# A change to a kernel

A Trainium2 kernel in raw Bass. Each change is traced through the code before it is run; then its result is given, and at the end why.

## The inputs

From the reference program:

~~~python
D_MODEL = 1024
BATCH = 1
SEQ = 256
DEPTH = 1
HEAD_DIM = 64
SB_HEADS = (D_MODEL // 2) // HEAD_DIM
DIFF_HEADS = (D_MODEL // 2) // (2 * HEAD_DIM)
SB_WIDTH = SB_HEADS * HEAD_DIM
DIFF_WIDTH = DIFF_HEADS * 2 * HEAD_DIM
MIX_WIDTH = SB_WIDTH + DIFF_WIDTH
IN_WIDTH = 3 * MIX_WIDTH
D_FF = -(-8 * D_MODEL // (3 * 256)) * 256
Q_BLOCK = 128
ROPE_THETA = 10000.0
NORM_EPS = 1e-6
SUBLN_EPS = 1e-5
DEPTH_2 = 2
N_Q_HEADS = 8
N_KV_HEADS = 2
Q_PER_KV = N_Q_HEADS // N_KV_HEADS
WINDOW = 128
ATTN_BLOCK = 128
ATTN_Q_WIDTH = N_Q_HEADS * HEAD_DIM
ATTN_KV_WIDTH = N_KV_HEADS * HEAD_DIM
N_RET_HEADS = 8
RET_KEY_DIM = 32
RET_VAL_DIM = 64
RET_CHUNK = 128
RET_QK_WIDTH = N_RET_HEADS * RET_KEY_DIM
RET_V_WIDTH = N_RET_HEADS * RET_VAL_DIM
D_FF_DENSE = 2816
N_EXPERTS = 8
TOP_K = 2
D_FF_EXPERT = 1408
N_DENSE_LAYERS = (DEPTH_2 + 1) // 2
N_MOE_LAYERS = DEPTH_2 // 2
IN_WIDTH_2 = sum(IN_SIZES)
DEEPNORM_ALPHA = (2 * DEPTH_2) ** 0.25
DEEPNORM_BETA = (8 * DEPTH_2) ** -0.25
def setup_inputs(seed=0):
    out = dict(first_inputs(seed))
    for name, value in second_inputs(seed + 1).items():
        if name != "x":
            out[name + "_2"] = value
    return out
def setup_inputs(seed=0):
    import zlib
    import numpy as np
    out = dict(_drawn_inputs(seed))
    spreads = {}
    factors = {'diff_q_norm_g': 4.317,
     'diff_k_norm_g': 5.42,
     'lambda_q1': 55.884,
     'lambda_k2': 2.822,
     'diff_subln_g': 4.792,
     'ffn_norm_g': 4.291,
     'ln_emb_g_2': 2.692,
     'ln_emb_b_2': 2.697,
     'b_gate_2': 52.355,
     'sink_logits_2': 61.75,
     'decay_fwd_2': 21.896,
     'decay_bwd_2': 22.016,
     'w_o_attn_2': 2.729,
     'router_b_2': 52.558}
    for name, (base, spread) in spreads.items():
        noise = np.random.default_rng([zlib.crc32(name.encode()), seed]).standard_normal(out[name].shape)
        drawn = base * np.exp(spread * noise) if base else spread * noise
        out[name] = jnp.asarray(drawn.astype(out[name].dtype))
    for name, factor in factors.items():
        out[name] = (out[name] * factor).astype(out[name].dtype)
    return out
~~~

## The kernel

This version passes the check below. Parts that the changes do not touch are left out, as marked.

~~~python
import math
from contextlib import ExitStack
import numpy as np
import concourse.bass as bass
from concourse import mybir
F32 = mybir.dt.float32
F32R = mybir.dt.float32r
U32 = mybir.dt.uint32
ALU = mybir.AluOpType
ACT = mybir.ActivationFunctionType
AX = mybir.AxisListType
P = 128
T = 256
TT = T // P
D = 1024
KT = D // P
F_DENSE = 2816
F_EXPERT = 1408
EXPERTS = 8
# ... lines 20 to 22 left out
FT_DENSE = F_DENSE // P
FT_EXPERT = F_EXPERT // P
RING = 3
UNIT = 2048
# ... lines 27 to 30 left out
ALPHA = 4 ** 0.25
# ... lines 32 to 34 left out
U_MIX = [U_FFN1 + 33, U_FFN1 + 33 + 27 + 33]
# ... lines 36 to 39 left out
EXPERT_UNITS = [(kind, c, half) for c in range(3) for kind in "GU" for half in range(2)] + \
    [("D", c, part) for part in range(3) for c in range(2)]
PER_EXPERT = len(EXPERT_UNITS)
RAW_MOE = 2 * RING
W_MOE = RING + 1
FT = F_EXPERT // P
def unit_width(m):
    kind, c, part = EXPERT_UNITS[m % PER_EXPERT]
# ... lines 48 to 57 left out
ORDER1 = [("unit", 0), ("unit", 1), ("sb_z", 0), ("unit", 2), ("unit", 3), ("unit", 4), ("sb_cum", 0),
          ("unit", 5), ("unit", 6), ("sb_pv", 0), ("sb_z", 1), ("unit", 7), ("unit", 8),
          ("sb_cum", 1), ("rot", 0), ("unit", 9), ("sb_pv", 1), ("rot", 1), ("unit", 10), ("unit", 11), ("d_t", 0), ("d_s", 0),
# ... lines 61 to 69 stand in the diff
          ("unit", 17), ("ret_norm", 0), ("ret_s", 6), ("ret_pv", 5), ("ret_s", 7), ("unit", 18), ("ret_pv", 6),
# ... lines 71 to 76 stand in the diff
    c = np.arange(P, dtype=np.float32)[None, :]
# ... lines 78 to 103 left out
def two_blocks(nc, A, const_dram, out):
    with ExitStack() as ctx:
# ... lines 106 to 110 left out
        w_hi = sb("w_hi", [P, RING, UNIT], F32R)
        w_lo = sb("w_lo", [P, RING, UNIT], F32R)
        xt_hi = sb("xt_hi", [P, KT, T], F32R)
        xt_lo = sb("xt_lo", [P, KT, T], F32R)
        mt_hi = sb("mt_hi", [P, KT, T], F32R)
        mt_lo = sb("mt_lo", [P, KT, T], F32R)
        h_hi_t = sb("h_hi_t", [P, 2, T], F32R)
        h_lo_t = sb("h_lo_t", [P, 2, T], F32R)
        zeros = sb("zeros", [P, 512], F32R)
        x = sb("x", [P, TT, D])
        gb = sb("gb", [P, 2, D])
        const = sb("const", list(CONST_TABLE.shape))
        small = sb("small", [P, 768])
        scr_at = nc.sbuf_base + (-nc.sbuf_base) % 32
        scr = sb("scr", [P, 16896])
        ps = ctx.enter_context(nc.psum_tensor("ps", [P, 8, 512], F32))
# ... lines 127 to 147 left out
        normed = area(14848, TT, D)
# ... lines 149 to 160 left out
        y_hi = over("y_hi", scr_at, 10240 + 2 * FT * P, 1024)
        y_lo = over("y_lo", scr_at, 11264 + 2 * FT * P, 1024)
        silu_m = area(15872, 512)
        hid_m = const[:, 512:1024]
        pick_now = [h_hi_t[:, 0, :], h_lo_t[:, 0, :]]
# ... lines 166 to 177 left out
        qaT, kaT, va = area(0, 4, T), area(1024, 2, T), area(1536, TT, P)
        qrT, krT, vr = area(1792, 2, T), area(2304, 2, T), area(2816, TT, 512)
        sg = area(3840, 2, TT, 512)
        gates = area(5888, TT, 2048)
        decay = area(9984, 8, 2, T)
# ... lines 183 to 191 left out
        mv = tiny(24, 4).rearrange("p (t s) -> p t s", t=TT)
        ms = tiny(28, 2)
        rstd = tiny(30, 2)
        ss = tiny(32, 32)
# ... lines 196 to 227 left out
        hi_ready, lo_ready, unit_used = sem("hi_ready"), sem("lo_ready"), sem("unit_used")
        evacuated = [sem("evacuated0"), sem("evacuated1")]
        silu_ready, hid_ready, hid_hi = sem("silu_ready"), sem("hid_ready"), sem("hid_hi")
        acc_done = sem("acc_done")
        silued, hid_rows, hid_turned = sem("silued"), sem("hid_rows"), sem("hid_turned")
        hid_hi_m, hid_pair = sem("hid_hi_m"), sem("hid_pair")
# ... lines 234 to 239 left out
        gb_landed, gb_used = sem("gb_landed"), sem("gb_used")
        var_ready, rstd_ready = sem("var_ready"), sem("rstd_ready")
        rows_ready, rows_turned, xt_hi_ready, xt_ready = sem("rows_ready"), sem("rows_turned"), sem("xt_hi_ready"), sem("xt_ready")
        zeroed = sem("zeroed")
        stored = sem("stored")
        S = {}
        def ev(name):
            if name not in S:
                S[name] = sem(name)
            return S[name]
# ... lines 250 to 257 left out
        def wait_evacuated(eng, q):
            eng.wait_ge(evacuated[q % 2], q // 2 + 1)
# ... lines 260 to 264 left out
        def _(sp):
# ... lines 266 to 285 left out
            def load_square(u, w, c):
                v = k_major(w)
                load(u, u % RING, v[:, 0:4, c:c + 256], v[:, 4:8, c:c + 256])
            def load_wide(u, w, c, k=0):
                v = k_major(w)
                load(u, u % RING, v[:, k:k + 2, c:c + 512], v[:, k + 2:k + 4, c:c + 512])
# ... lines 292 to 298 left out
            for n, (_, c) in list(enumerate(IN1))[1:]:
                load_square(U_IN1 + n, A["w_in"][0], c)
            for n in range(4):
# ... lines 302 to 311 stand in the diff
                    load_wide(U_MIX[l] + 21 + n, A["w_o_ret_2"][l], n * 512)
                for n in range(4):
                    load_wide(U_MIX[l] + 23 + n, A["w_out_2"][l], n // 2 * 512, n % 2 * 4)
                if l == 0:
                    load_ffn(U_FFN2, A["ffn_w1_2"][0], A["ffn_w3_2"][0], A["ffn_w2_2"][0])
            def load_moe(m, e):
                kind, c, part = EXPERT_UNITS[m % PER_EXPERT]
# ... lines 319 to 332 left out
                dst = raw_moe[m % RAW_MOE][:, 0:rows * width].rearrange("p (k n) -> p k n", n=width)
# ... lines 334 to 348 left out
                        load_spill(k + 1)
# ... lines 350 to 358 stand in the diff
                return v.rearrange("(a n) -> a n", a=1).partition_broadcast(P) if len(v.shape) == 1 else v.partition_broadcast(P)
            norms = [(A["attn_norm_g"][0], None), (A["ffn_norm_g"][0], None),
# ... lines 361 to 373 left out
            pool.wait_ge(unit_used, 2)
            for i, name in enumerate(("lambda_q1", "lambda_k1", "lambda_q2", "lambda_k2")):
                pool.dma_start(lam4[:, i, :], row(A[name][0], 64)).then_inc(small1_landed, 16)
            pool.dma_start(gq[:, 0, :], row(A["diff_q_norm_g"][0], 64)).then_inc(small1_landed, 16)
            pool.dma_start(gq[:, 1, :], row(A["diff_k_norm_g"][0], 64)).then_inc(small1_landed, 16)
            pool.dma_start(gsub, row(A["diff_subln_g"][0], P)).then_inc(small1_landed, 16)
# ... lines 380 to 386 stand in the diff
                load_norm(3 + 2 * l)
                if l == 0:
                    pool.dma_start(rw_raw[:, :].rearrange("p (k n) -> p k n", n=8), k_major(A["router_w_2"][0])).then_inc(ev("router_landed"), 16)
                    pool.dma_start(rb, row(A["router_b_2"][0], 8)).then_inc(ev("router_landed"), 16)
                for n in range(4):
# ... lines 392 to 394 left out
                    pool.dma_start(b_row, row(A["b_gate_2"][l, n * 512:(n + 1) * 512], 512)).then_inc(ev("b_row"), 16)
# ... lines 396 to 402 stand in the diff
            load_norm(6)
# ... lines 404 to 411 left out
        def _(act):
# ... lines 413 to 427 left out
            def take_turned(n, t, half):
                act.wait_ge(rows_turned, 4 * n + 2 * t + half + 1)
                A_(xt_hi[:, 4 * half:4 * half + 4, t * P:(t + 1) * P],
                   ps[:, 2 + 2 * t + half, :].rearrange("p (k s) -> p k s", k=4), ACT.Copy).then_inc(xt_hi_ready, 1)
            def norm(n, turned=True):
                fetch_table(ACT.Sqrt)
# ... lines 434 to 441 stand in the diff
                act.wait_ge(var_ready, 1)
                A_(rstd[:, 0:1], ms[:, 0:1], ACT.Sqrt).then_inc(rstd_ready, 1)
                act.wait_ge(x_landed[1], 16)
                A_(normed[:, 1, :], x[:, 1, :], ACT.Square, accum_out=ss[:, 0:1]).then_inc(ev("second_squared"), 1)
                act.wait_ge(ev("first_half"), 16)
                A_(w_hi[:, 0, 0:1024], raw[:, 0, 0:1024], ACT.Copy).then_inc(ev("first_hi"), 1)
# ... lines 448 to 526 left out
            def ffn_pair(u, s0, h, count):
                for j in range(2):
                    act.wait_ge(unit_used, u + j + 1)
                    A_(silu_t[:, j, :], ps[:, (s0[1] + j) % 2, 0:T], ACT.Silu).then_inc(silu_ready, 1)
                    act.wait_ge(hid_ready, h + j + 1)
                    A_(h_hi_t[:, j, :], hid[:, j, :], ACT.Copy).then_inc(hid_hi, 1)
                    split_hi(u + j + RING, (s0[0] + j) % RING, count[j])
                split_hi(u + 2 + RING, (s0[0] + 2) % RING, count[2])
# ... lines 535 to 542 left out
            def mixer(l):
                U, Q = U_MIX[l], Q_MIX[l]
                def evac_wide(n):
                    done = [evacuated[(Q + n - 1 + t) % 2] for t in range(TT)]
                    for t in range(TT):
# ... lines 548 to 577 stand in the diff
# ... lines 578 to 581 left out
                def log_decay(_):
# ... lines 583 to 713 left out
        def _(dve):
            link = Chain(dve, dve_step)
            TTo, TS, STT, CP = nc.vector.tensor_tensor, nc.vector.tensor_scalar, nc.vector.scalar_tensor_tensor, nc.vector.tensor_copy
            def split_lo(u, slot):
                dve.wait_ge(hi_ready, u + 1)
                TTo(w_lo[:, slot, :], raw[:, slot, :], w_hi[:, slot, :].bitcast(F32), ALU.subtract).then_inc(lo_ready, 1)
# ... lines 720 to 722 left out
            def low_of(dst_lo, dst_hi, bank, wait_for, count, done):
                dve.wait_ge(wait_for, count)
# ... lines 725 to 732 stand in the diff
                        last = part_stats(t, c)
                    link(last)
                    link(nc.vector.bn_aggr(mv[:, t, :], stats[:, t, :, :]))
                    if rms:
                        link(TTo(ms[:, t:t + 1], mv[:, t, 0:1], mv[:, t, 0:1], ALU.mult))
# ... lines 738 to 763 stand in the diff
                TS(ss[:, 0:groups], ss[:, 0:groups], 1.0 / width, eps, ALU.mult, ALU.add).then_inc(ev("group_var"), 1)
# ... lines 765 to 768 left out
            def take_low(t, half):
                dve.wait_ge(xt_hi_ready, 2 * t + half + 1)
# ... lines 771 to 773 left out
            def first_norm():
# ... lines 775 to 779 left out
                TS(ms[:, 0:1], ms[:, 0:1], mv[:, 0, 1:2], RMS_EPS, ALU.add, ALU.add).then_inc(var_ready, 1)
                dve.wait_ge(gb_landed, 16)
                dve.wait_ge(x_landed[1], 16)
                for t in range(TT):
                    if t:
                        dve.wait_ge(ev("second_squared"), 1)
# ... lines 786 to 799 stand in the diff
# ... lines 800 to 918 left out
            def ffn_pair(u, s0, h, last=False):
                for j in range(2):
                    bank = (s0[1] + j) % 2
                    dve.wait_ge(silu_ready, h + j + 1)
                    up = ps[:, bank, T:2 * T]
                    TTo(hid[:, j, :], up, silu_t[:, j, :], ALU.mult).then_inc(hid_ready, 1)
                    dve.wait_ge(hid_hi, h + j + 1)
                    TTo(h_lo_t[:, j, :], hid[:, j, :], h_hi_t[:, j, :].bitcast(F32), ALU.subtract).then_inc(evacuated[bank], 1)
                    split_lo(u + j + RING, (s0[0] + j) % RING)
                if not last:
# ... lines 929 to 935 stand in the diff
            def ffn(u0, q0, h0):
                pairs = FT_DENSE // 2
# ... lines 938 to 943 left out
            def mixer(l):
                U, Q = U_MIX[l], Q_MIX[l]
                def unit(n):
                    if n in (12, 14, 16, 18):
                        c = (n - 12) // 2
                        dve.wait_ge(ev("b_row"), 16 * (4 * l + c + 1))
                        for t in range(TT):
# ... lines 951 to 957 stand in the diff
                def log_decay(_):
                    dve.wait_ge(ev("lg_exp"), l + 1)
                    TS(lg_t[:, 2, :], lg_t[:, 1, :], 1.0, None, ALU.add).then_inc(ev("lg_one"), 1)
# ... lines 961 to 968 left out
                def decays(n):
                    dve.wait_ge(ev("decay_exp"), 4 * l + (n + 1) % 4 + 1)
                    on = table("ahead_on").rearrange("p (d i) -> p d i", d=2)
                    two = decay[:, 2 * n:2 * n + 2]
# ... lines 973 to 1087 left out
            norm(4, ready=add_acc(1, ALPHA), after=U_MIX[1] - 1)
            dve.wait_ge(ev("router_hi"), 1)
            TTo(rw_lo[:, :], rw_raw[:, :], rw_hi[:, :].bitcast(F32), ALU.subtract).then_inc(ev("router_split"), 1)
            norm(5, begun=1, ready=mixer(1), after=U_MOE - 1)
            dve.wait_ge(xt_ready, 4 * 6)
            CP(ms[:, 0:1], ms[:, 1:2]).then_inc(ev("routing"), 1)
            dve.wait_ge(ev("logit_turned"), 1)
            link(TTo(logit, ps[:, 3, 32:48].rearrange("p (t n) -> p t n", t=TT), rb.unsqueeze(1).to_broadcast([P, TT, 8]), ALU.add))
            for t in range(TT):
                last = nc.vector.max(top8[:, t, :], logit[:, t, :])
# ... lines 1098 to 1131 left out
            def split_moe(m):
                if m >= PER_EXPERT * PASSES:
                    return
                s, width = m % W_MOE, unit_width(m)
# ... lines 1136 to 1141 left out
            def find_spills():
                link(TS(spill_tmp[:, 0, :], count_f, SLOTS + 0.5, None, ALU.is_gt))
                link(CP(spill_tmp[:, 1, :], spill_tmp[:, 0, :]))
                a, b = 1, 2
                for step in (1, 2, 4):
                    CP(spill_tmp[:, b, 0:step], spill_tmp[:, a, 0:step])
                    link(TTo(spill_tmp[:, b, step:], spill_tmp[:, a, step:], spill_tmp[:, a, 0:EXPERTS - step], ALU.add))
# ... lines 1149 to 1154 stand in the diff
                    last = CP(spill_in[:, t, 2, :], gate8[:, 0, t, :])
                link(last)
                for t in range(TT):
                    last = TTo(spill_of[:, t], spill_in[:, t].unsqueeze(2).to_broadcast([P, 3, SPILLS, EXPERTS]),
                               spill_on.unsqueeze(1).to_broadcast([P, 3, SPILLS, EXPERTS]), ALU.mult)
                link(last)
                link(nc.vector.tensor_reduce(spill_qty, spill_of, AX.X, ALU.add))
                TTo(spill_of[:, 0, 0], spill_on, count_f.unsqueeze(1).to_broadcast([P, SPILLS, EXPERTS]), ALU.mult)
                link(TTo(spill_of[:, 0, 1], spill_on, table("slot")[:, 0:EXPERTS].unsqueeze(1).to_broadcast([P, SPILLS, EXPERTS]), ALU.mult))
                link(nc.vector.tensor_reduce(spill_two, spill_of[:, 0, 0:2], AX.X, ALU.add))
                CP(spill[:, :], spill_two.rearrange("p a k -> p (a k)")).then_inc(ev("spill_ready"), 1)
            def pick_spills():
                for t in range(TT):
                    CP(spill_told[:, t, :, 0], table("token")[:, t:t + 1].to_broadcast([P, SPILLS]))
                    CP(spill_told[:, t, :, 1], spill_qty[:, t, 2, :])
                    for k in range(SPILLS):
                        last = TS(spill_pick[:, t, k, :], table("slot")[:, 0:P], spill_qty[:, t, 0, k:k + 1], spill_qty[:, t, 1, k:k + 1],
                                  ALU.is_equal, ALU.mult)
                last.then_inc(ev("spill_picks"), 1)
# ... lines 1174 to 1177 left out
            def expert(e):
# ... lines 1179 to 1201 left out
                split_moe(m + 8)
# ... lines 1203 to 1209 stand in the diff
                    take_rows(e + 1, 0, 2)
                gate_up(1)
# ... lines 1212 to 1220 stand in the diff
                split_moe(m + 15)
# ... lines 1222 to 1233 left out
            for half in range(2):
                take_rows(0, half, 2 + half)
            for e in range(EXPERTS):
                expert(e)
            def spilled(k):
# ... lines 1239 to 1250 stand in the diff
        @block.tensor
        def _(pe):
            MM, TR = nc.tensor.matmul, nc.tensor.transpose
            def product(dst, a_hi, a_lo, b_hi, b_lo, start, stop):
                MM(dst, a_hi, b_hi, start=start, stop=False)
                MM(dst, a_hi, b_lo, start=False, stop=False)
                return MM(dst, a_lo, b_hi, start=False, stop=stop)
            def weights_still(s, col, dst, xh=xt_hi, xl=xt_lo, step=256, fresh=None):
                for k in range(KT):
                    if fresh is not None and k % 4 == 0:
                        pe.wait_ge(xt_ready, 4 * fresh + 3 + k // 4 if fresh else 2 + k // 2)
                    if fresh == 0 and k == 4:
                        pe.wait_ge(lo_ready, 1)
                    w = slice(k * step + col, k * step + col + P)
                    last = product(dst, w_hi[:, s, w], w_lo[:, s, w], xh[:, k, :], xl[:, k, :], k == 0, k == KT - 1)
                return last
            def tokens_still(s, t, dst, xh=xt_hi, xl=xt_lo, k0=0, nk=KT, step=256, col=0, width=256, start=True, stop=True):
                for k in range(nk):
                    w = slice(k * step + col, k * step + col + width)
                    tok = slice(t * P, (t + 1) * P)
                    last = product(dst, xh[:, k0 + k, tok], xl[:, k0 + k, tok], w_hi[:, s, w], w_lo[:, s, w], start and k == 0, stop and k == nk - 1)
                return last
            def begin(u, q):
                pe.wait_ge(lo_ready, u + 1)
                if q >= 2:
# ... lines 1276 to 1283 stand in the diff
            def turn_four(src, done):
                for k in range(4):
                    for t in range(TT):
                        last = TR(ps[:, 2 + k // 2, k % 2 * T + t * P:k % 2 * T + (t + 1) * P], src[:, t, k * P:(k + 1) * P], ident)
                    if k % 2:
                        last.then_inc(done, 1)
            pe.wait_ge(ev("ident_landed"), 16)
            turn_rows(0, normed)
            def unit1(n):
# ... lines 1293 to 1297 left out
                for c in range(2):
                    dst = ps[:, n % 2, c * 256:(c + 1) * 256]
# ... lines 1300 to 1387 left out
            def wo(n):
# ... lines 1389 to 1392 left out
                for t in range(TT):
                    for k in range(KT // 2 if n < 2 else 0, KT):
                        w = slice(k * 256, k * 256 + 256)
                        tok, s = slice(t * P, (t + 1) * P), u % RING
# ... lines 1397 to 1400 left out
                last.then_inc(unit_used, 1)
            tasks = {"unit": unit1, "sb_z": sb_z, "sb_cum": sb_cum, "sb_pv": sb_pv, "rot": lambda n: None, "d_t": d_t,
                     "d_s": d_s, "d_p": lambda n: None, "d_x": d_x, "d_pv": d_pv, "d_rows": lambda n: None, "d_norm": d_norm,
# ... lines 1404 to 1410 stand in the diff
                    pe.wait_ge(evacuated[bank], half_q[j])
                    weights_still(s, 0, ps[:, bank, 0:T], step=P, fresh=fresh if j == 0 else None)
                    for k in range(KT):
# ... lines 1414 to 1481 stand in the diff
                    for i in range(4):
# ... lines 1483 to 1487 left out
                def gqa_t(g):
# ... lines 1489 to 1494 left out
                def gqa_pv(g):
# ... lines 1496 to 1503 left out
                def gqa_out(_):
                    pe.wait_ge(ev("attn_rows"), l + 1)
# ... lines 1506 to 1512 stand in the diff
                    else:
# ... lines 1514 to 1516 left out
                        last = MM(ps[:, 2 + h % 2, k * T:(k + 1) * T], krT[r, h // 4, k * P:(k + 1) * P], qrT[r, h // 4, :], start=True, stop=True)
# ... lines 1518 to 1524 stand in the diff
                    pe.wait_ge(ev("r_weights"), n + 1)
                    e = slice(h * 64, h * 64 + 64)
# ... lines 1527 to 1566 left out
# ... lines 1567 to 1573 stand in the diff
                         "gqa_rows": nothing, "gqa_out": gqa_out, "ret_s": ret_s, "ret_pv": ret_pv, "sigmoid": nothing,
# ... lines 1575 to 1611 left out
            def turn_gathered(e, half, bank):
                place, count = rows_place(e)
                pe.wait_ge(rows_gathered[place], 16 * count)
                for k in range(4):
# ... lines 1616 to 1628 stand in the diff
                more = e + 1 < PASSES
                xh, xl = ([v[:, k * P:(k + 1) * P] for k in range(KT)] for v in (xg_hi[e % 2], xg_lo[e % 2]))
                def rows(p):
                    kind, c, half = EXPERT_UNITS[p]
# ... lines 1633 to 1662 left out
                def down(p):
                    _, c, part = EXPERT_UNITS[p]
                    s = (e * PER_EXPERT + p) % W_MOE
                    first, n = DOWN_TILES[part]
                    pe.wait_ge(lo_ready, u + p + 1)
                    pe.wait_ge(hid_pair, 3 * e + part + 1)
                    if c and part == 0:
                        pe.wait_ge(hid_rows, 3 * e + 3)
                    for j in range(n):
                        at = (first + j) * P
                        w = slice(j * 512, (j + 1) * 512)
                        last = product(ps[:, 3 - 2 * c, :], h_hi_m[:, at:at + P], h_lo_m[:, at:at + P], wh_moe[s][:, w], wl_moe[s][:, w],
                                       part == 0 and j == 0, part == 2 and j == n - 1)
                    last.then_inc(unit_used, 1)
# ... lines 1677 to 1684 left out
# ... lines 1685 to 1696 stand in the diff
# ... lines 1697 to 1704 left out
                if more:
                    pe.wait_ge(hid_pair, 3 * e + 2)
# ... lines 1707 to 1709 left out
                down(14)
                down(15)
# ... lines 1712 to 1722 stand in the diff
# ... lines 1723 to 1728 left out
            def spilled(k):
                n = pe.value_load(spill[0:1, k:k + 1], min_val=0, max_val=T)
                with pe.If(n > SLOTS):
                    expert(EXPERTS + k)
                    if k + 1 < SPILLS:
# ... lines 1734 to 1742 stand in the diff
# ... lines 1743 to 1760 left out
~~~

## The check

Each version is built for the chip and then run in the instruction-level simulator with its race detector on. The run must end, and the outputs must be finite and agree with the reference within bounds. A version can fail by a data race, a semaphore race, a deadlock, NaN or inf, wrong values, a read of memory that it has not written, or a refusal by the build. The simulator fills memory that was never written with NaN and refuses most reads of bytes that still belong to an earlier tile. The race detector takes semaphore waits and drains, with what follows from them, as order. Queue order serves between TensorE's matmuls and transposes, except in the row-tile case below; on another engine it does not order a compute instruction's write after an earlier compute instruction's read, whatever the distance. It also counts as data races, when nothing orders them, two engines on one PSUM bank and 32-partition quadrant, reads included; two matmuls from different row tiles of one tiling mode into one bank and quadrant; and two Pool instructions in which different Q7 cores both read or both write the same 16 partitions, the cores being counted from each operand's start partition. A wait on an engine's compute instruction covers its earlier compute instructions. Most reads of SBUF or PSUM bytes last written under another tensor's name are refused, padding included.

## Change 1, to the kernel above

~~~diff
--- before.py
+++ after.py
@@ -61,9 +61,9 @@
           ("d_s", 1), ("wo_half", 0), ("d_p", 0), ("d_x", 0), ("d_p", 1), ("d_pv", 0), ("d_x", 1), ("d_pv", 1),
           ("d_rows", 0), ("wo_half", 1), ("d_norm", 0),
           ("wo", 0), ("wo", 1), ("wo", 2), ("wo", 3)]
-ORDER2 = [("unit", 0), ("unit", 1), ("log_decay", 0), ("unit", 2), ("gqa_s", 0), ("unit", 3), ("unit", 4),
-          ("gqa_t", 0), ("unit", 5), ("decay", 3), ("unit", 6), ("gqa_s", 1), ("gqa_pv", 0), ("unit", 7), ("unit", 8),
-          ("gqa_t", 1), ("unit", 9), ("unit", 10), ("gqa_pv", 1), ("gqa_rows", 0), ("unit", 11), ("gqa_out", 0),
+ORDER2 = [("unit", 0), ("unit", 1), ("unit", 2), ("unit", 3), ("log_decay", 0), ("unit", 4), ("gqa_s", 0), ("unit", 5),
+          ("decay", 3), ("unit", 6), ("gqa_t", 0), ("unit", 7), ("gqa_s", 1), ("gqa_pv", 0), ("unit", 8), ("unit", 9),
+          ("gqa_t", 1), ("unit", 10), ("gqa_pv", 1), ("gqa_rows", 0), ("unit", 11), ("gqa_out", 0),
           ("decay", 0), ("unit", 12), ("ret_s", 0), ("decay", 1), ("ret_s", 1), ("unit", 13), ("ret_pv", 0), ("ret_s", 2),
           ("decay", 2), ("unit", 14), ("ret_pv", 1), ("ret_s", 3), ("unit", 15), ("ret_pv", 2), ("ret_s", 4),
           ("sigmoid", 0), ("ret_pv", 3), ("ret_mean", 0), ("unit", 16), ("ret_var", 0), ("ret_s", 5), ("ret_pv", 4),
@@ -71,6 +71,8 @@
           ("sigmoid", 1), ("ret_pv", 7), ("ret_mean", 1), ("ret_t", 0), ("ret_var", 1), ("ret_norm", 1), ("ya", 0), ("ya", 1),
           ("ya_out", 0), ("ret_t", 1), ("next", 19), ("ya_out", 1), ("next", 20), ("yr", 0), ("next", 21), ("yr", 1),
           ("merge", 0), ("merge", 1), ("next", 22), ("out", 0), ("out", 1), ("out", 2), ("out", 3)]
+MIX_COLS = [1792, 1792, 0, 256, 512, 768, 1024, 1280, 1280] + [2304 + (n - 9) // 2 * 512 for n in range(9, 19)]
+PAIRS = [0, 7, 9, 11, 13, 15, 17, 23, 25]
 CONSTS = {}
 def constants():
     p = np.arange(P, dtype=np.float32)[:, None]
@@ -302,10 +304,11 @@
                 load_square(U_WO + n, A["w_o"][0], n * 256)
             load_ffn(U_FFN1, A["w_gate"][0], A["w_up"][0], A["w_down"][0])
             for l in range(2):
-                for n in range(5):
-                    load_square(U_MIX[l] + n, A["w_in_2"][l], n * 256)
-                for n in range(5, 19):
-                    load_wide(U_MIX[l] + n, A["w_in_2"][l], (n - 5) // 2 * 512 + 1280, (n - 5) % 2 * 4)
+                for n, c in enumerate(MIX_COLS):
+                    if 2 <= n < 7:
+                        load_square(U_MIX[l] + n, A["w_in_2"][l], c)
+                    else:
+                        load_wide(U_MIX[l] + n, A["w_in_2"][l], c, 0 if n in PAIRS else 4)
                 for n in range(2):
                     load_wide(U_MIX[l] + 19 + n, A["w_o_attn_2"][l], n * 512)
                 for n in range(2):
@@ -350,9 +353,11 @@
             sp.wait_ge(ev("spill_ready"), 1)
             load_spill(0)
             for t in range(TT):
-                sp.wait_ge(rows_ready, 2 * 6 + t + 1)
-                sp.dma_start(out[0, t * P:(t + 1) * P, :], x[:, t, :]).then_inc(stored, 16)
-            sp.wait_ge(stored, 16 * TT)
+                for half in range(2):
+                    c = slice(half * 512, half * 512 + 512)
+                    sp.wait_ge(rows_ready, 4 * 6 + 2 * t + half + 1)
+                    sp.dma_start(out[0, t * P:(t + 1) * P, c], x[:, t, c]).then_inc(stored, 16)
+            sp.wait_ge(stored, 16 * 2 * TT)
         @block.gpsimd
         def _(pool):
             def row(v, n):
@@ -380,7 +385,7 @@
             load_norm(1)
             load_norm(2)
             for l in range(2):
-                pool.wait_ge(rows_ready, 2 * (2 + 2 * l) + 2)
+                pool.wait_ge(rows_ready, 4 * (2 + 2 * l) + 4)
                 pool.dma_start(sink, row(A["sink_logits_2"][l], 8)).then_inc(ev("mix_small"), 16)
                 pool.dma_start(lg_t[:, 0, 0:8], row(A["decay_fwd_2"][l], 8)).then_inc(ev("mix_small"), 16)
                 pool.dma_start(lg_t[:, 0, 8:16], row(A["decay_bwd_2"][l], 8)).then_inc(ev("mix_small"), 16)
@@ -396,7 +401,7 @@
                 if l == 0:
                     load_norm(4)
             for t in range(TT):
-                pool.wait_ge(rows_ready, 2 * 5 + t + 1)
+                pool.wait_ge(rows_ready, 4 * 5 + 2 * t + 2)
                 pool.dma_start(x_dram[t * P:(t + 1) * P, :], x[:, t, :]).then_inc(x_stored[t], 16)
             for t in range(TT):
                 pool.wait_ge(x_stored[t], 16)
@@ -434,8 +439,7 @@
                 for t in range(TT):
                     act.wait_ge(var_ready, 2 * n + t + 1)
                     A_(rstd[:, t:t + 1], ms[:, t:t + 1], ACT.Sqrt).then_inc(rstd_ready, 1)
-                if turned:
-                    for t in range(TT):
+                    if turned:
                         for half in range(2):
                             take_turned(n, t, half)
             def first_norm():
@@ -548,30 +552,30 @@
                         if t:
                             act.wait_ge(unit_used, U + n + 1)
                         else:
-                            act.wait_ge(ev("first_rows"), 9 * l + (n - 4) // 2)
+                            act.wait_ge(ev("first_rows"), 9 * l + PAIRS.index(n - 1) + 1)
                         src = ps[:, (Q + n - 1 + t) % 2, :]
-                        if n == 6:
+                        if n == 8:
                             A_(vr[:, t, :], src, ACT.Copy).then_inc(done[t], 1)
                         else:
-                            A_(sg[:, (n - 8) // 2, t, :], src, ACT.Silu).then_inc(done[t], 1)
+                            A_(sg[:, n // 10, t, :], src, ACT.Silu).then_inc(done[t], 1)
                 def unit(n):
                     src = ps[:, (Q + n) % 2, :]
                     two = src.rearrange("p (t c) -> p t c", t=2)
-                    if n in (6, 8, 10):
+                    if n in (1, 8, 10):
                         evac_wide(n)
                     else:
                         act.wait_ge(unit_used, U + n + 1)
                     done = evacuated[(Q + n) % 2]
-                    if n < 2:
-                        A_(qaT[:, 2 * n:2 * n + 2, :], two, ACT.Copy).then_inc(done, 1)
-                    elif n == 2:
+                    if n in (2, 3):
+                        A_(qaT[:, 2 * n - 4:2 * n - 2, :], two, ACT.Copy).then_inc(done, 1)
+                    elif n == 4:
                         for half in range(2):
                             for head in range(2):
                                 A_(kaT[64 * half:64 * half + 64, head, :], src[64 * head:64 * head + 64, 0:T], ACT.Copy)
                         A_(va, src[:, T:2 * T].rearrange("p (t c) -> p t c", t=2), ACT.Copy).then_inc(done, 1)
-                    elif n == 3:
+                    elif n == 5:
                         A_(qrT, two, ACT.Copy).then_inc(done, 1)
-                    elif n == 4:
+                    elif n == 6:
                         A_(krT, two, ACT.Copy, scale=32 ** -0.5).then_inc(done, 1)
                     split_next(U + n)
                 def sigmoid(c):
@@ -725,8 +729,8 @@
                 TTo(dst_lo, ps[:, bank, :].rearrange("p (k t) -> p k t", k=2), dst_hi.bitcast(F32), ALU.subtract).then_inc(done, 1)
             def part_stats(t, c):
                 return nc.vector.bn_stats(stats[:, t, c, :], x[:, t, c * 512:(c + 1) * 512])
-            def norm(n, rms=False, turned=True, ready=None, begun=0, between=None, after=None):
-                for t in range(TT):
+            def norm(n, rms=False, turned=True, ready=None, begun=0, after=None):
+                def head(t):
                     if ready is not None:
                         ready(t)
                     for c in range(begun, 2):
@@ -738,26 +742,36 @@
                         TS(ms[:, t:t + 1], ms[:, t:t + 1], mv[:, t, 1:2], RMS_EPS, ALU.add, ALU.add).then_inc(var_ready, 1)
                     else:
                         TS(ms[:, t:t + 1], mv[:, t, 1:2], LN_EPS, None, ALU.add).then_inc(var_ready, 1)
-                dve.wait_ge(gb_landed, 16 * (n + 1 + max(n - 1, 0)))
-                for t in range(TT):
+                def tail(t):
+                    halves = [slice(0, 512), slice(512, D)]
                     dve.wait_ge(rstd_ready, 2 * n + t + 1)
                     link(nc.vector.reciprocal(rstd[:, t:t + 1], rstd[:, t:t + 1]))
                     if rms:
-                        STT(normed[:, t, :], x[:, t, :], rstd[:, t:t + 1], gb[:, 0, :], ALU.mult, ALU.mult).then_inc(rows_ready, 1)
+                        for c in halves:
+                            STT(normed[:, t, c], x[:, t, c], rstd[:, t:t + 1], gb[:, 0, c], ALU.mult, ALU.mult).then_inc(rows_ready, 1)
                     else:
-                        link(STT(x[:, t, :], x[:, t, :], mv[:, t, 0:1], gb[:, 0, :], ALU.subtract, ALU.mult))
-                        STT(x[:, t, :], x[:, t, :], rstd[:, t:t + 1], gb[:, 1, :], ALU.mult, ALU.add).then_inc(rows_ready, 1)
-                dve.wait_ge(rows_ready, 2 * (n + 1))
+                        for c in halves:
+                            last = STT(x[:, t, c], x[:, t, c], mv[:, t, 0:1], gb[:, 0, c], ALU.subtract, ALU.mult)
+                        link(last)
+                        for c in halves:
+                            STT(x[:, t, c], x[:, t, c], rstd[:, t:t + 1], gb[:, 1, c], ALU.mult, ALU.add).then_inc(rows_ready, 1)
+                def lows(t):
+                    for half in range(2):
+                        dve.wait_ge(xt_hi_ready, 4 * n + 2 * t + half + 1)
+                        k, s = slice(4 * half, 4 * half + 4), slice(t * P, (t + 1) * P)
+                        TTo(xt_lo[:, k, s], ps[:, 2 + 2 * t + half, :].rearrange("p (k s) -> p k s", k=4),
+                            xt_hi[:, k, s].bitcast(F32), ALU.subtract).then_inc(xt_ready, 1)
+                head(0)
+                dve.wait_ge(gb_landed, 16 * (n + 1 + max(n - 1, 0)))
+                tail(0)
+                head(1)
+                if turned:
+                    lows(0)
+                tail(1)
+                if turned:
+                    lows(1)
+                dve.wait_ge(rows_ready, 4 * (n + 1))
                 CP(ms[:, 0:1], rstd[:, 0:1]).then_inc(gb_used, 1)
-                if between is not None:
-                    between()
-                if turned:
-                    for t in range(TT):
-                        for half in range(2):
-                            dve.wait_ge(xt_hi_ready, 4 * n + 2 * t + half + 1)
-                            k, s = slice(4 * half, 4 * half + 4), slice(t * P, (t + 1) * P)
-                            TTo(xt_lo[:, k, s], ps[:, 2 + 2 * t + half, :].rearrange("p (k s) -> p k s", k=4),
-                                xt_hi[:, k, s].bitcast(F32), ALU.subtract).then_inc(xt_ready, 1)
                 if after is not None:
                     split_next(after)
             def group_rstd(n, eps, width, groups):
@@ -786,14 +800,15 @@
                         TS(ms[:, 1:2], ss[:, 0:1], 1.0 / D, RMS_EPS, ALU.mult, ALU.add).then_inc(var_ready, 1)
                     dve.wait_ge(rstd_ready, t + 1)
                     link(nc.vector.reciprocal(rstd[:, t:t + 1], rstd[:, t:t + 1]))
-                    STT(normed[:, t, :], x[:, t, :], rstd[:, t:t + 1], gb[:, 0, :], ALU.mult, ALU.mult).then_inc(rows_ready, 1)
+                    for c in (slice(0, 512), slice(512, D)):
+                        STT(normed[:, t, c], x[:, t, c], rstd[:, t:t + 1], gb[:, 0, c], ALU.mult, ALU.mult).then_inc(rows_ready, 1)
                 take_low(0, 0)
                 dve.wait_ge(ev("first_hi"), 1)
                 TTo(w_lo[:, 0, 0:1024], raw[:, 0, 0:1024], w_hi[:, 0, 0:1024].bitcast(F32), ALU.subtract).then_inc(ev("first_lo"), 1)
                 take_low(1, 0)
                 take_low(0, 1)
                 take_low(1, 1)
-                dve.wait_ge(rows_ready, 2)
+                dve.wait_ge(rows_ready, 4)
                 CP(ms[:, 0:1], rstd[:, 0:1]).then_inc(gb_used, 1)
                 dve.wait_ge(hi_ready, 1)
                 TTo(w_lo[:, 0, 1024:2048], raw[:, 0, 1024:2048], w_hi[:, 0, 1024:2048].bitcast(F32), ALU.subtract).then_inc(lo_ready, 1)
@@ -929,7 +944,10 @@
                     split_lo(u + 2 + RING, (s0[0] + 2) % RING)
             def add_acc(n, alpha):
                 def tile(t):
-                    dve.wait_ge(acc_done, n + 1)
+                    if t:
+                        dve.wait_ge(unit_used, U_MIX[n])
+                    else:
+                        dve.wait_ge(acc_done, n + 1)
                     v = x[:, t, :].rearrange("p (c n) -> p c n", c=2)
                     link(STT(v, v, alpha, ps[:, 2 + 2 * t:4 + 2 * t, :], ALU.mult, ALU.add))
                 return tile
@@ -951,7 +969,7 @@
                             if t:
                                 dve.wait_ge(unit_used, U + n + 1)
                             else:
-                                dve.wait_ge(ev("first_rows"), 9 * l + (n - 4) // 2)
+                                dve.wait_ge(ev("first_rows"), 9 * l + PAIRS.index(n - 1) + 1)
                             bank = (Q + n - 1 + t) % 2
                             TTo(gates[:, t, c * 512:(c + 1) * 512], ps[:, bank, :], b_row, ALU.add).then_inc(evacuated[bank], 1)
                     split_next(U + n)
@@ -1149,6 +1167,8 @@
                     a, b = b, a
                 for k in range(SPILLS):
                     last = STT(spill_on[:, k, :], spill_tmp[:, a, :], k + 1.0, spill_tmp[:, 0, :], ALU.is_equal, ALU.mult)
+                link(last)
+            def sum_spills():
                 for t in range(TT):
                     TS(spill_in[:, t, 0, :], rank8[:, t, :], -float(SLOTS), None, ALU.add)
                     CP(spill_in[:, t, 1, :], sel8[:, 0, t, :])
@@ -1203,7 +1223,7 @@
                 take_hidden(0)
                 pick_tokens()
                 split_moe(m + 9)
-                if e == 1:
+                if e == 3:
                     place_spills()
                 split_moe(m + 10)
                 if more:
@@ -1212,9 +1232,8 @@
                 split_moe(m + 11)
                 split_moe(m + 12)
                 take_hidden(1)
-                if e == 0:
-                    find_spills()
-                    pick_spills()
+                if e < 3:
+                    (find_spills, sum_spills, pick_spills)[e]()
                 split_moe(m + 13)
                 split_moe(m + 14)
                 gate_up(2)
@@ -1239,12 +1258,13 @@
                 n = dve.value_load(spill[0:1, k:k + 1], min_val=0, max_val=T)
                 with dve.If(n > SLOTS):
                     expert(EXPERTS + k)
+                    dve.wait_ge(ev("scattered"), k + 2)
                     if k + 1 < SPILLS:
                         spilled(k + 1)
             dve.wait_ge(ev("spill_ready"), 1)
+            dve.wait_ge(ev("scattered"), 1)
             spilled(0)
             def add_moe(t):
-                dve.wait_ge(ev("moe_done"), 1)
                 v = x[:, t, :].rearrange("p (c n) -> p c n", c=2)
                 link(STT(v, v, ALPHA, ps[:, 4 + 2 * t:6 + 2 * t, :], ALU.mult, ALU.add))
             norm(6, turned=False, ready=add_moe)
@@ -1276,8 +1296,9 @@
                     wait_evacuated(pe, q - 2)
             def turn_rows(n, rows):
                 for t in range(TT):
-                    pe.wait_ge(rows_ready, 2 * n + t + 1)
                     for k in range(KT):
+                        if k % 4 == 0:
+                            pe.wait_ge(rows_ready, 4 * n + 2 * t + k // 4 + 1)
                         last = TR(ps[:, 2 + 2 * t + k // 4, k % 4 * P:(k % 4 + 1) * P], rows[:, t, k * P:(k + 1) * P], ident)
                         if k % 4 == 3:
                             last.then_inc(rows_turned, 1)
@@ -1404,7 +1425,7 @@
                      "wo_half": wo_half, "wo": wo}
             for name, n in ORDER1:
                 tasks[name](n)
-            def ffn_pair(u, s0, half_q, fresh=None):
+            def ffn_pair(u, s0, half_q, fresh=None, closes=False):
                 for j in range(2):
                     s, bank = (s0[0] + j) % RING, (s0[1] + j) % 2
                     pe.wait_ge(lo_ready, u + j + 1)
@@ -1414,68 +1435,85 @@
                         w = slice(1024 + k * P, 1024 + (k + 1) * P)
                         last = product(ps[:, bank, T:2 * T], w_hi[:, s, w], w_lo[:, s, w], xt_hi[:, k, :], xt_lo[:, k, :], k == 0, k == KT - 1)
                     last.then_inc(unit_used, 1)
-                if fresh is not None:
-                    clear_acc()
                 s = (s0[0] + 2) % RING
                 pe.wait_ge(lo_ready, u + 3)
-                for j in range(2):
-                    pe.wait_ge(evacuated[(s0[1] + j) % 2], half_q[j] + 1)
+                def down(j, t):
+                    tok = slice(t * P, (t + 1) * P)
+                    for c in range(2):
+                        w = slice(j * 1024 + c * 512, j * 1024 + (c + 1) * 512)
+                        last = product(ps[:, 2 + 2 * t + c, :], h_hi_t[:, j, tok], h_lo_t[:, j, tok], w_hi[:, s, w], w_lo[:, s, w],
+                                       fresh is not None and j == 0, closes and j == 1)
+                    return last
+                if closes:
+                    for j in range(2):
+                        pe.wait_ge(evacuated[(s0[1] + j) % 2], half_q[j] + 1)
                     for t in range(TT):
-                        tok = slice(t * P, (t + 1) * P)
-                        for c in range(2):
-                            w = slice(j * 1024 + c * 512, j * 1024 + (c + 1) * 512)
-                            dst = ps[:, 2 + 2 * t + c, :]
-                            MM(dst, h_hi_t[:, j, tok], w_hi[:, s, w], start=False, stop=False)
-                            MM(dst, h_hi_t[:, j, tok], w_lo[:, s, w], start=False, stop=False)
-                            last = MM(dst, h_lo_t[:, j, tok], w_hi[:, s, w], start=False, stop=False)
-                last.then_inc(unit_used, 1)
-            def clear_acc():
-                pe.wait_ge(zeroed, 1)
-                for b in range(4):
-                    MM(ps[:, 2 + b, :], zeros[:, 0:P], zeros[:, :], start=True, stop=False)
-            def close_acc():
-                for b in range(4):
-                    last = MM(ps[:, 2 + b, :], zeros[:, 0:P], zeros[:, :], start=False, stop=True)
-                last.then_inc(acc_done, 1)
+                        for j in range(2):
+                            last = down(j, t)
+                        if t == 0:
+                            last.then_inc(acc_done, 1)
+                    last.then_inc(unit_used, 1)
+                else:
+                    for j in range(2):
+                        pe.wait_ge(evacuated[(s0[1] + j) % 2], half_q[j] + 1)
+                        for t in range(TT):
+                            last = down(j, t)
+                    last.then_inc(unit_used, 1)
             def ffn(u0, q0, fresh):
+                pairs = FT_DENSE // 2
                 ffn_pair(u0, (u0, q0), [(q0 + j) // 2 for j in range(2)], fresh)
-                with pe.Fori(1, FT_DENSE // 2) as i:
+                with pe.Fori(1, pairs - 1) as i:
                     ffn_pair(u0 + i * 3, (u0, q0), [i + (q0 + j) // 2 for j in range(2)])
-                close_acc()
+                ffn_pair(u0 + 3 * (pairs - 1), (u0, q0), [pairs - 1 + (q0 + j) // 2 for j in range(2)], closes=True)
             turn_rows(1, normed)
             ffn(U_FFN1, Q_FFN1, 1)
             turn_rows(2, x)
             def mixer(l):
                 U, Q = U_MIX[l], Q_MIX[l]
-                def wide_unit(n, part):
+                def wide_part(n, part, t):
                     u, q = U + n, Q + n - part
                     pe.wait_ge(lo_ready, u + 1)
+                    if part == 0:
+                        wait_evacuated(pe, q + t - 2)
+                    return tokens_still(u % RING, t, ps[:, (q + t) % 2, :], k0=4 * part, nk=4, step=512, width=512,
+                                        start=part == 0, stop=part == 1)
+                def wide_unit(n, part):
                     for t in range(TT):
-                        if part == 0:
-                            wait_evacuated(pe, q + t - 2)
-                        last = tokens_still(u % RING, t, ps[:, (q + t) % 2, :], k0=4 * part, nk=4, step=512, width=512,
-                                            start=part == 0, stop=part == 1)
+                        last = wide_part(n, part, t)
                         if part and t == 0:
                             last.then_inc(ev("first_rows"), 1)
                     last.then_inc(unit_used, 1)
+                def by_rows(n, fresh=None):
+                    for t in range(TT):
+                        for part in range(2):
+                            if fresh is not None:
+                                pe.wait_ge(xt_ready, 4 * fresh + 2 * t + part + 1)
+                            last = wide_part(n + part, part, t)
+                            if part and t == 0:
+                                last.then_inc(ev("first_rows"), 1)
+                            if t:
+                                last.then_inc(unit_used, 1)
                 def unit(n):
                     u, q = U + n, Q + n
                     s = u % RING
-                    if n >= 5:
-                        wide_unit(n, (n - 5) % 2)
+                    if n == 0:
+                        by_rows(0, fresh=2 + 2 * l)
+                    if n < 2:
+                        return
+                    if n >= 7:
+                        wide_unit(n, 0 if n in PAIRS else 1)
                         return
                     begin(u, q)
-                    if n == 2:
+                    if n == 4:
                         weights_still(s, 0, ps[:, q % 2, 0:T])
                         for t in range(TT):
                             last = tokens_still(s, t, ps[:, q % 2, T + t * P:T + (t + 1) * P], col=P, width=P)
                     else:
                         for c in range(2):
-                            dst = ps[:, q % 2, c * 256:(c + 1) * 256]
-                            last = weights_still(s, c * P, dst, fresh=2 + 2 * l if n == 0 else None)
+                            last = weights_still(s, c * P, ps[:, q % 2, c * 256:(c + 1) * 256])
                     last.then_inc(unit_used, 1)
                 def gqa_s(g):
-                    for q in range(3):
+                    for q in (2, 3, 4):
                         wait_evacuated(pe, Q + q)
                     if g:
                         pe.wait_ge(ev("g_probsT"), 2 * l + g)
@@ -1506,7 +1544,7 @@
                     turn_four(attn, ev("attn_turned"))
                 def ret_s(h):
                     n = 8 * l + h
-                    for q in (3, 4):
+                    for q in (5, 6):
                         wait_evacuated(pe, Q + q)
                     if h < 2:
                         pe.wait_ge(ev("attn_mt"), 2 * l + 2)
@@ -1518,7 +1556,7 @@
                     last.then_inc(ev("r_scores"), 1)
                 def ret_pv(h):
                     n = 8 * l + h
-                    for q in (5, 6):
+                    for q in (7, 8):
                         wait_evacuated(pe, Q + q)
                     if h == 4:
                         pe.wait_ge(ev("ret_centred"), 2 * l + 1)
@@ -1567,7 +1605,10 @@
                 def out_unit(n):
                     if n == 0:
                         pe.wait_ge(ev("merged_xt"), 4 * l + 4)
-                    wide_unit(23 + n, n % 2)
+                    if n < 2:
+                        wide_unit(23 + n, n % 2)
+                    elif n == 2:
+                        by_rows(25)
                 def nothing(n):
                     pass
                 tasks = {"unit": unit, "log_decay": nothing, "decay": nothing, "gqa_s": gqa_s, "gqa_t": gqa_t, "gqa_pv": gqa_pv,
@@ -1616,13 +1657,13 @@
                     d = half * 512 + k * P
                     last = TR(ps[:, bank, k * P:(k + 1) * P], x_rows[place][:, d:d + P], ident)
                 last.then_inc(x_turned, 1)
-            def scatter(e, c):
+            def scatter(e, c, stop=False):
                 pe.wait_ge(y_ready, 2 * e + c + 1)
                 pe.wait_ge(pick_ready, e + 1)
                 for t in range(TT):
                     tok, v, dst = slice(t * P, (t + 1) * P), slice(c * 512, c * 512 + 512), ps[:, 4 + 2 * t + c, :]
                     MM(dst, pick_now[e % 2][:, tok], y_hi[:, v], start=False, stop=False)
-                    last = MM(dst, pick_now[e % 2][:, tok], y_lo[:, v], start=False, stop=False)
+                    last = MM(dst, pick_now[e % 2][:, tok], y_lo[:, v], start=False, stop=stop)
                 return last
             def expert(e):
                 u = U_MOE + e * PER_EXPERT
@@ -1685,12 +1726,12 @@
                 rows(4)
                 turn_hidden(0)
                 rows(5)
-                if e == 1:
+                if e == 3:
                     tell_spills()
                 rows(6)
                 if more:
                     pe.wait_ge(hid_pair, 3 * e + 1)
-                    if e == 1:
+                    if e == 3:
                         pe.wait_ge(ev("slots_ready"), 3)
                     turn_gathered(e + 1, 0, 2)
                 rows(7)
@@ -1712,11 +1753,11 @@
                 down(16)
                 down(17)
                 if e >= EXPERTS - 1:
-                    for c in range(2):
-                        scatter(e, c)
+                    scatter(e, 0, stop=True)
+                    scatter(e, 1, stop=True).then_inc(ev("scattered"), 1)
             def tell_spills():
                 pe.wait_ge(ev("spill_picks"), 1)
-                pe.wait_ge(hid_pair, 3 * 1 + 1)
+                pe.wait_ge(hid_pair, 3 * 3 + 1)
                 for k in range(SPILLS):
                     for t in range(TT):
                         last = MM(ps[:, 2, 2 * k:2 * k + 2], spill_pick[:, t, k, :], spill_told[:, t, k, :], start=t == 0, stop=t == 1)
@@ -1734,9 +1775,6 @@
                         spilled(k + 1)
             pe.wait_ge(ev("spill_ready"), 1)
             spilled(0)
-            for b in range(4):
-                last = MM(ps[:, 4 + b, :], zeros[:, 0:P], zeros[:, :], start=False, stop=True)
-            last.then_inc(ev("moe_done"), 1)
 _INS = ["x", "attn_norm_g", "w_in", "diff_q_norm_g", "diff_k_norm_g", "lambda_q1", "lambda_k1", "lambda_q2",
         "lambda_k2", "diff_subln_g", "w_o", "ffn_norm_g", "w_gate", "w_up", "w_down", "ln_emb_g_2", "ln_emb_b_2",
         "w_in_2", "b_gate_2", "sink_logits_2", "decay_fwd_2", "decay_bwd_2", "w_o_attn_2", "w_o_ret_2", "w_out_2",
~~~

### Trace

1. Hunks in order.
- ORDER2 is reordered. MIX_COLS and PAIRS are new, and the mixer loads follow them.
- Output DMAs go by half row. `rows_ready` counts 4 per norm in the SP and Pool waits.
- ACT `norm` interleaves the square root with `take_turned`. ACT units are renumbered (`qaT`, `kaT`, `va`, `qrT`, `krT`, `vr`, `sg`).
- DVE `norm` becomes head/tail/lows, and `first_norm` goes by halves.
- `add_acc` waits per t. The `first_rows` counts use PAIRS.
- Spill work is spread over e = 0 to 3. `scattered` replaces `moe_done`.
- PE: `turn_rows` by half; `ffn_pair` without the zero matmuls; `by_rows`; renumbered waits; `stop` in `scatter`.

2. Columns. The old wide load used `(n - 5) // 2 * 512 + 1280`: 1280 (vr), 1792 (sg 0), 2304 (sg 1), then gates up to 4352. The new list gives units 0,1 = 1792, units 2..6 = 0..1024 square, 7,8 = 1280, 9,10 = 2304, 11,12 = 2816 and 17,18 = 4352. `0 if n in PAIRS else 4` gives k = 0 for 0,7,9,...,17 and 4 for 1,8,...,18. On ACT, n = 8 writes `vr`, n = 1 writes `sg[:, 0]` (1//10) and n = 10 writes `sg[:, 1]`. These match.

3. `first_rows`. Pairs 0,7,9,11,13,15,17,23,25 are nine per layer, so 9*l holds. Unit 1 waits 9l+1, unit 8 waits 9l+2, unit 10 waits 9l+3, and DVE unit 12 waits 9l+4 and 18 waits 9l+7. PE increments in that order, each on part 1 with t = 0, and `by_rows` does so exactly once. The output pairs keep numbers 8 and 9.

4. Banks of units 0 and 1. `wide_part` uses q = Q+n-part, so both parts use Q+t. ACT reads `(Q + n - 1 + t) % 2` = (Q+t)%2 and increments the same parity. Unit 2 begins after `wait_evacuated(q-2)` = Q, and unit 3 after Q+1. Total evacuations stay two per pair. In `by_rows` the t = 0 pass waits Q-2 and t = 1 waits Q-1, both FFN evacuations.

5. Can `by_rows(0)` hang, since it needs two split units before any `unit_used`? DVE's last FFN pair runs `split_lo(u + j + RING)` for j = 0,1, which are U and U+1. Only U+2 waits for the norm's `after`. For `by_rows(25)`, unit 26 is three after 23, which is used earlier. ACT unit 0 waits `unit_used` U+1, fired at t = 1 part 0, which needs no evacuation by ACT of this pair. No cycle is visible.

6. `xt_ready` in `by_rows`: 4*fresh+2t+part+1. With fresh = 2: 9, 10, 11, 12. `lows(0)` yields 9 and 10 for k 0-3 and 4-7 of t = 0, `lows(1)` the rest. Each part reads only its k half and token tile, and units 2 onward come after all four.

7. Norm interleaving. DVE: head(0), tail(0), head(1), lows(0), tail(1), lows(1). ACT: sqrt 0, turned (0,0),(0,1), sqrt 1, turned (1,*). ACT's turns for t = 0 need `rows_turned` 4n+1, 4n+2, which need `rows_ready` 4n+1, 4n+2 from tail(0). lows(0) needs those ACT copies. tail(1) needs sqrt 1, whose `var_ready` comes from head(1), before lows(0). There is no cycle.

8. Does tail(0) expose a PSUM conflict with head(1)? PE turns t = 0 into banks 2,3 while `add_acc` with t = 1 reads 4,5. PE turns t = 1 only at `rows_ready` 4n+3, after head(1). Mixer outputs sit in banks 0,1. ACT reads bank 2+2t+half before DVE does, by `xt_hi_ready`. Norm 1's call is in left-out lines, so whether it has a `ready` cannot be read.

9. DVE order inside the tail. The two first-stage `STT`s are followed by `link(last)`, and a wait on the later covers the earlier. head(1) writes index 1 of `stats`, `mv` and `ms` while tail(0) reads index 0. After the second `STT` of a half no later instruction writes that half, so the half-row output DMA at 25..28 is safe. `stored` is awaited at 64, the full total.

10. FFN. With `fresh is not None and j == 0`, the first matmul in each of banks 2..5 has start; every (t, c) is a distinct bank. The Trainium skill's PSUM page says start clears the `has_written` bits of the whole bank, not the data, and overwrites what it writes, so no zero matmul is needed. `weights_still` has waited `xt_ready` 4*fresh+4 by then, so the transposed rows were read. The loop covers i = 1..9 and the closing pair is i = 10: units u0+30..32, slots as s0 because 30 is a multiple of 3, and half counts 10+(q0+j)//2. `unit_used` still rises by 33.

11. Early read of the accumulator. `acc_done` fires on t = 0, j = 1, c = 1, when banks 2,3 are complete. PE then writes 4,5 only. t = 1 waits `unit_used` U_MIX[n], which is U_FFN1+33 for n = 0 and the next FFN's end for n = 1. Different banks, so no collision.

12. Removed wait: `clear_acc` held `pe.wait_ge(zeroed, 1)`. Does a later use of `zeros` lose its cover? The MoE banks 4..7 still need an opening, since every `scatter` has start=False. Those lines are left out, as is the writer of `zeros`. If the opening has its own wait, or the writer is a compute instruction and PE waits before the opening on a later compute instruction of that engine, the order holds. This remains an open risk, not a shown fault.

13. Renumbered consumers. gqa_s waits Q+2..Q+4 (qaT, kaT, va), after unit 4 in ORDER2. ret_s waits Q+5, Q+6; ret_pv Q+7, Q+8. These match the ACT assignments. `gqa_s(1)` waits `g_probsT` 2l+1 and follows `gqa_t(0)`, so all engines share one order. `sg[:, 0]` is written earlier and decay(3) now precedes gqa_t(0): decay(3) is words 13056..14080, and in the old order it was also written between gqa_s(0) and gqa_s(1). The gqa scratch addresses are left out.

14. Spills. find at e = 0 ends in `link(last)`, sum at 1, pick at 2, and DVE's place and PE's tell at 3. `spill_picks` is set at e = 2, before tell at 3. The `hid_pair` value is 3*3+1, and the `slots_ready` 3 wait moved to e == 3 with it. Pool's gather order is left out; it would hang only if it waited on `slots_ready` 3 before expert 3's rows.

15. `scattered`: expert 7 gives 1, expert 8+k gives k+2. DVE waits 1 before `spilled(0)` and k+2 inside the branch, matching PE's branch on the same value. The wait covers all earlier scatters, so `add_moe` reads complete banks 4..7. Expert 8 adds after stop=True: the Trainium skill says `last_mm` behaves as 0x0, so on the chip bits stay set and adding continues.

16. Other counts: Pool waits 4*5+2t+2 = 22, 24, and 4*(2+2l)+4 = 12, 20. `first_norm` makes 4. All agree. `between` is gone from `norm`; no printed call passes it.

17. The printed lines close every count. The riskiest new access is DVE's read of banks 2,3 while PE finishes 4,5, closed by `last.then_inc(acc_done, 1)` at t = 0 and `dve.wait_ge(unit_used, U_MIX[n])`. The remaining doubts are the lost `zeroed` wait and the unseen Pool order. The forecast is a pass, with a data race as the next candidate.

Verdict before the run: it passes the check (chance of passing: 75 in 100).

### Result

The version failed with a data race.

~~~text
RaceCondition: Single-core race (core 0)
WRITE(small) without proper synchronization with prior op WRITE(small) which is DVE instruction #671, but this WRITE is only synchronized with DVE instructions through #670.
Prior Instruction I-4071 : DVE TensorCopy wait:S[rows_ready]>=24 out=[dt.float32@small_set+28:[[768, 128], [1, 1]]] in=[dt.float32@small_set+30:[[768, 128], [1, 1]]]  update:S[gb_used]++1
Current Instruction I-4075 : DVE TensorCopy wait:S[xt_ready]>=24 out=[dt.float32@small_set+28:[[768, 128], [1, 1]]] in=[dt.float32@small_set+29:[[768, 128], [1, 1]]]  update:S[routing]++1
~~~

## Why change 1 failed

Another version passed the same check. Against the failing version (the hunks that bear on the fault; 3 others are left out):

~~~diff
--- before.py
+++ after.py
@@ -1108,7 +1108,7 @@
             TTo(rw_lo[:, :], rw_raw[:, :], rw_hi[:, :].bitcast(F32), ALU.subtract).then_inc(ev("router_split"), 1)
             norm(5, begun=1, ready=mixer(1), after=U_MOE - 1)
             dve.wait_ge(xt_ready, 4 * 6)
-            CP(ms[:, 0:1], ms[:, 1:2]).then_inc(ev("routing"), 1)
+            CP(ss[:, 0:1], ms[:, 1:2]).then_inc(ev("routing"), 1)
             dve.wait_ge(ev("logit_turned"), 1)
             link(TTo(logit, ps[:, 3, 32:48].rearrange("p (t n) -> p t n", t=TT), rb.unsqueeze(1).to_broadcast([P, TT, 8]), ALU.add))
             for t in range(TT):
~~~

The message pairs two DVE copies into `ms[:, 0:1]`. I-4071 is the closing `CP(ms[:, 0:1], rstd[:, 0:1])` of `norm(5)`, with `gb_used` on completion. I-4075 is `CP(ms[:, 0:1], ms[:, 1:2])`, behind `dve.wait_ge(xt_ready, 4 * 6)`.

The change moved the `xt_lo` subtractions ahead of the `gb_used` copy. Before the change, the `xt_lo` subtractions that increment `xt_ready` came after the copy. Six norms give four increments each, so 24 is the last subtraction of `norm(5)`; waiting for it covered the earlier copy. Now `lows(1)` issues those subtractions first and the copy follows. The wait reaches instruction #670, and the copy is #671. Its own `rows_ready` wait orders it after the rows, and no printed wait between it and I-4075 names `gb_used`.

The rule, from the check and the message: a wait on an engine's compute instruction covers it and that engine's earlier compute instructions, never a later one, and DVE queue order alone does not order two writes.

Hunk 1 sends the routing copy to `ss[:, 0:1]`, so the two no longer share bytes. That cures this pair.

On a chip the overlap looks harmless: both copies serve as signals, and `norm(6)` rewrites `ms` before ScalarE reads it. This was not run on a chip.

The trace in hindsight. No step visited the closing `CP(ms[:, 0:1], rstd[:, 0:1]).then_inc(gb_used, 1)`, which the subtractions now precede. Step 1 called the hunk "head/tail/lows" and left the copy out. Step 7 listed the new DVE order but stopped at lows(1), testing only for a cycle. Step 9 looked at `x`, `stats`, `mv` and `ms` within a norm and never at the copy after both tiles. Step 16 checked counts, and the `xt_ready` count of 24 is indeed right; what changed is which instructions lie before that increment.

The diff showed it: the copy is an unchanged line, the removed `xt_ready` loop stands below it, and the added `lows(1)` stands above it. The unchanged lines after `norm(5, begun=1, ready=mixer(1), after=U_MOE - 1)` print the wait and the second write to the same word. Step 17's "The printed lines close every count" was therefore true of counts but did not close order. Its two remaining doubts left this pair out, and its forecast of a pass was wrong.

To carry over. When an instruction is moved past a semaphore increment on its own engine, find each later wait on that semaphore that used to cover it, and check what next writes the same bytes, dummy destinations included.
